# A change to a kernel

A Trainium2 kernel in raw Bass. Each change is traced through the code before it is run; then its result is given, and at the end why.

## The inputs

From the reference program:

~~~python
D_MODEL = 2048
BATCH = 1
SEQ = 256
DEPTH = 1
EPS = 1e-6
NSA_HEAD_DIM = 128
NSA_HEADS = D_MODEL // 256
NSA_KV_GROUPS = 2
NSA_HPG = NSA_HEADS // NSA_KV_GROUPS
NSA_WIDTH = NSA_HEADS * NSA_HEAD_DIM
NSA_KV_WIDTH = NSA_KV_GROUPS * NSA_HEAD_DIM
CMP_BLOCK = 32
CMP_STRIDE = 16
SLC_BLOCK = 64
SLC_TOPK = 16
WINDOW = 512
Q_BLOCK = 128
SEL_BIG = 1e6
RWKV_HEAD_DIM = 64
RWKV_HEADS = D_MODEL // 128
RWKV_WIDTH = RWKV_HEADS * RWKV_HEAD_DIM
W_RANK = 64
A_RANK = 64
G_RANK = 160
LNX_EPS = 64e-5
NSA_COLS = NSA_WIDTH + 6 * NSA_KV_WIDTH + 3 * NSA_HEADS
RWKV_COLS = 3 * RWKV_WIDTH + W_RANK + A_RANK + G_RANK
IN_COLS = NSA_COLS + RWKV_COLS
MIX_WIDTH = NSA_WIDTH + RWKV_WIDTH
MEM_TOKENS = 256
MEM_HEADS = 4
MEM_HEAD_DIM = D_MODEL // MEM_HEADS
N_GROUPS = 4
EXPERTS_PER_GROUP = 8
N_EXPERTS = N_GROUPS * EXPERTS_PER_GROUP
TOP_K_INNER = 2
EXPERT_FF = 256
kernel_name = "hymba_nsa_rwkv7_hiermoe_layer"
~~~

The reference program's inputs, by name, type and shape:

~~~text
x: float32 [1, 256, 2048]
mem: float32 [1, 256, 2048]
ln1_g: float32 [1, 2048]
w_in: float32 [1, 2048, 5944]
cmp_pos_k: float32 [1, 32, 128]
cmp_w1_k: float32 [1, 4096, 128]
cmp_w2_k: float32 [1, 128, 128]
cmp_pos_v: float32 [1, 32, 128]
cmp_w1_v: float32 [1, 4096, 128]
cmp_w2_v: float32 [1, 128, 128]
nsa_norm_g: float32 [1, 1024]
rwkv_mu: float32 [1, 3360]
rwkv_w0: float32 [1, 1024]
rwkv_w_up: float32 [1, 64, 1024]
rwkv_a0: float32 [1, 1024]
rwkv_a_up: float32 [1, 64, 1024]
rwkv_g_up: float32 [1, 160, 1024]
rwkv_k_k: float32 [1, 1024]
rwkv_k_a: float32 [1, 1024]
rwkv_r_k: float32 [1, 16, 64]
rwkv_lnx_g: float32 [1, 1024]
rwkv_lnx_b: float32 [1, 1024]
w_out: float32 [1, 2048, 2048]
ln_mem_g: float32 [1, 2048]
ln2_g: float32 [1, 2048]
wq_mem: float32 [1, 2048, 2048]
wk_mem: float32 [1, 2048, 2048]
wv_mem: float32 [1, 2048, 2048]
wo_mem: float32 [1, 2048, 2048]
ln3_g: float32 [1, 2048]
router_group_w: float32 [1, 2048, 4]
router_group_b: float32 [1, 4]
router_expert_w: float32 [1, 2048, 32]
router_expert_b: float32 [1, 32]
moe_w_gate: float32 [1, 32, 2048, 256]
moe_w_up: float32 [1, 32, 2048, 256]
moe_w_down: float32 [1, 32, 256, 2048]
lnf_g: float32 [2048]
~~~

## The kernel

This version passes the check below. Parts that the changes do not touch are left out, as marked.

~~~python
from contextlib import ExitStack
import concourse.bass as bass
from concourse import mybir
F32 = mybir.dt.float32
F32R = mybir.dt.float32r
I32 = mybir.dt.int32
ALU = mybir.AluOpType
ACT = mybir.ActivationFunctionType
AX = mybir.AxisListType
P = 128
T, D = 256, 2048
NT = T // P
NC = D // P
# ... lines 14 to 16 left out
CMP, STRIDE = 32, 16
NCMP = (T - CMP) // STRIDE + 1
KAPPA = 0.6065306597126334
# ... lines 20 to 25 stand in the diff
MH, MHD = 4, 512
NGR, EPG, NE, FF = 4, 8, 32, 256
CAP = P
UC = 256
RING = 4
# ... lines 31 to 38 left out
    def at(self, key):
        return self.sem, self.value[key]
    def mark(self, key):
        assert self.steps[self.n] == key, (self.steps[self.n], key)
        self.n += 1
        return self.sem, 1
def decoder_layer(nc, x_in, mem, ln1_g, w_in, cmp_pos_k, cmp_w1_k, cmp_w2_k, cmp_pos_v, cmp_w1_v,
# ... lines 46 to 50 left out
    with ctx:
        def sem(name):
            return ctx.enter_context(nc.semaphore(name))
        ARENA = 52992
        FIXED = 25280
        arenas = [ctx.enter_context(nc.sbuf_tensor("arena_fixed", [P, FIXED], F32)),
                  ctx.enter_context(nc.sbuf_tensor("arena_phases", [P, ARENA - FIXED], F32))]
# ... lines 58 to 64 left out
            def take(self, *dims):
                n = 1
                for d in dims:
                    n *= d
                assert self.at + n <= self.end, (self.at, n, self.end)
                k = int(self.at >= FIXED)
                assert k or self.at + n <= FIXED
                v = arenas[k][:, self.at - k * FIXED:self.at + n - k * FIXED]
                self.at += n
                if len(dims) == 1:
                    return v
                names = "abcde"[:len(dims)]
                kw = {c: d for c, d in zip(names[1:], dims[1:])}
                return v.rearrange(f"p ({' '.join(names)}) -> p {' '.join(names)}", **kw)
        UN = NC * UC
        fixed = Region(0, FIXED)
        ring = fixed.take(RING, UN)
        hT_at = fixed.at
        hT = fixed.take(NC, T)
        concat_at = fixed.at
        concatT = fixed.take(NC, T)
        ident = fixed.take(P)
# ... lines 87 to 93 stand in the diff
        maskc = fixed.take(2, 16)
        biasc = fixed.take(2, 16)
# ... lines 96 to 98 left out
        r1 = Region(start, ARENA)
        qT = r1.take(NH, T)
        kvc = r1.take(4, T)
# ... lines 102 to 110 stand in the diff
        wad = r1.take(2, T)
        gds = r1.take(2, T)
# ... lines 113 to 134 stand in the diff
        keep2 = r2.at
        biasw = r2.take(2, T)
# ... lines 137 to 172 left out
        r5.at = -(-r5.at // 8) * 8
# ... lines 174 to 181 left out
        G = take_over("gather_onehots", NT, P)
# ... lines 183 to 225 left out
        bank = [ctx.enter_context(nc.psum_tensor(f"bank{i}", [P, 512], F32)) for i in range(8)]
        def b2(i, n=2):
            return bank[i][:, :].rearrange("p (a b) -> p a b", a=n)
# ... lines 229 to 236 left out
        def rkv(g):
            for j in range(3):
                units.append((("rkv", g, j), win, R0 + j * RW + g * UC))
        rkv(0)
# ... lines 241 to 243 left out
        nsa_col.update({("kc", 0): 1024, ("vc", 0): 1280, ("ks", 0): 1536, ("vs", 0): 1792,
                        ("kw", 0): 2048, ("vw", 0): 2304})
# ... lines 246 to 255 stand in the diff
        units.append(("mem", "mem", 0))
        wkm = wk_mem[0].rearrange("(c p) n -> p c n", p=P)
# ... lines 258 to 285 left out
        dve_self, act_self, pool_self = sem("dve_self"), sem("act_self"), sem("pool_self")
# ... lines 287 to 299 left out
        pool_c = Progress(sem("pool_constants"), ["clear", "ident", "masks", "nsa", "moe"])
        pe_c = Progress(sem("pe_params"), ["prm"])
        dve_c = Progress(sem("dve_params"), ["prm", "mixm", "gds"])
        act_c = Progress(sem("act_params"), ["tm"])
# ... lines 304 to 329 stand in the diff
        dve_n = Progress(sem("dve_norm"), [k for n in NORMS for k in
                                           [(n, "var"), (n, "xn")] + [(n, "out", f) for f in range(fills[n])]]
# ... lines 332 to 342 left out
        act_a = Progress(sem("act_nsa"), ["hc", "th"] + [
# ... lines 344 to 376 left out
        def freed(u):
# ... lines 378 to 380 left out
            if key == "mem":
                return pe_n.at(("nm", 7))
# ... lines 383 to 389 stand in the diff
        def flat(ap):
            return ap.rearrange("p a b -> p (a b)")
        block = ctx.enter_context(nc.Block())
        @block.sync
        def _(sp):
            def load(u):
# ... lines 396 to 401 left out
                dst = unit_kc(s)
                if key in ("x", "mem"):
                    src = (x_in if key == "x" else mem)[0].rearrange("(t p) d -> p t d", p=P)
                    dst = slot(s).rearrange("p (t d) -> p t d", t=NT)
                elif key in ("w1k", "w1v"):
                    w1 = (cmp_w1_k if key == "w1k" else cmp_w1_v)[0]
                    src = w1.rearrange("(l d) f -> d l f", d=HD)
                    dst = slot(s).rearrange("p (l f) -> p l f", l=CMP)
                elif key == "misc":
                    sp.dma_start(dst[:, :, P:2 * P], win[:, :, R0 + 3 * RW:R0 + 3 * RW + P]).then_inc(s_gl[0], 16)
                    src, dst = win[:, :, R0 + 3 * RW + P:R0 + 3 * RW + 2 * P], dst[:, :, 0:P]
                elif key == "misc2":
                    sp.dma_start(dst[:, :, 0:24], win[:, :, 2560:2584]).then_inc(s_gl[1], 16)
                    src, dst = win[:, :, R0 + 3 * RW + 256:R0 + 3 * RW + 288], dst[:, :, 32:64]
                else:
                    src = wcols(src, c0)
                sp.dma_start(dst, src).then_inc(ring_full[s], 16)
# ... lines 419 to 423 left out
            for w, r, n in rows:
                src = (rwkv_r_k[0].rearrange("(a b) d -> a (b d)", b=2) if w is None
                       else w[0].rearrange("(a b) -> a b", b=P))
                sp.dma_start(tA[r:r + n, 0, 0:P], src).then_inc(s_prm, 16)
# ... lines 428 to 432 left out
            sp.dma_start(tB[28:60, 0, 0:P], cmp_pos_k[0]).then_inc(s_prm, 16)
            sp.dma_start(tB[60:92, 0, 0:P], cmp_pos_v[0]).then_inc(s_prm, 16)
# ... lines 435 to 527 left out
        def _(pe):
            def project(u, m):
                key = units[u][0]
                b, s, half, c = bank[order[u] % 2], u % RING, m // NC, m % NC
# ... lines 532 to 576 left out
            pe.wait_ge(*pool_c.at("ident"))
            pe.transpose(bank[2][:, 0:P], tA[:, 0, 0:P], ident)
            pe.transpose(bank[2][:, P:2 * P], tB[:, 0, 0:P], ident).then_inc(*pe_c.mark("prm"))
            norm_transposes("n1", x_slot, 8)
            pe.wait_ge(*dve_n.at(("n1", "out", 7)))
            for u in range(1, fill_of[0][0]):
                for m in range(2 * NC):
# ... lines 584 to 601 stand in the diff
                              start=True, stop=True)
                for pi in range(2):
                    mm = pe.matmul(bank[3][:, pi * T:pi * T + T], aup[0:64, pi * P:pi * P + P], wad[0:64, 1, :],
                                   start=True, stop=True)
                mm.then_inc(*pe_rw.mark(("wa", g)))
                gap()
                pe.wait_ge(*dve_rw.at(("kx2", g)))
                pe.matmul(bank[4][:, :], bd64, tG.rearrange("p a b -> p (a b)"), start=True, stop=True)\
# ... lines 610 to 706 stand in the diff
                pe.matmul(bank[6][:, :], bd64, tA.rearrange("p a b -> p (a b)"), start=True, stop=True)\
                  .then_inc(*pe_rw.mark(("mean", g)))
                gap()
# ... lines 710 to 720 stand in the diff
            pe.wait_ge(*pool_a.at("blk"))
            for i, key in enumerate(("w1k", "w1v")):
# ... lines 723 to 972 left out
        def _(act):
# ... lines 974 to 983 left out
            def copy_out(u):
# ... lines 985 to 995 left out
                elif key[0] == "rkv":
                    act.wait_ge(*(dve_rw.at(("mix", key[1] - 1)) if key[1] else dve_c.at("mixm")))
                    ins = nc.scalar.copy(zraw[:, 2 * key[2]:2 * key[2] + 2, 1:T + 1], b2(i))
                else:
                    j = key[1]
                    if key[0] == "mv":
                        dst = vm[:, :, j * UC:j * UC + UC]
                    elif key[0] in ("vs", "vw"):
                        dst = vsw[:, ("vs", "vw").index(key[0])]
                    else:
                        into, at = {"q": (qT, 2 * j), "mk": (kmT, 2 * j), "kc": (kvc, 0), "vc": (kvc, 2),
                                    "ks": (ksw, 0), "kw": (ksw, 2)}[key[0]]
                        dst = into[:, at:at + 2, :]
# ... lines 1009 to 1012 left out
            act.wait_ge(*pool_c.at("masks"))
# ... lines 1014 to 1018 left out
            A(gds[:, 0, :], z[:, 0, :], ACT.Tanh, scale=0.5)
            A(gds[0:32, 1, :], z[0:32, 3, :], ACT.Tanh, scale=0.5).then_inc(*act_c.mark("tm"))
            for u in first[2:]:
# ... lines 1022 to 1034 stand in the diff
                    ins = A(tB[:, pi, :], b2(3)[:, pi, :], ACT.Tanh, bias=prm2[:, ca:ca + 1], scale=0.5)
                ins.then_inc(*act_rw.mark(("th", g)))
                gap()
                act.wait_ge(*dve_rw.at(("D", g)))
                A(flat(tE), flat(tD), ACT.Exp, scale=-KAPPA)
                A(flat(tH), flat(tD), ACT.Exp, scale=KAPPA)
                A(flat(tA), flat(tA), ACT.Exp, scale=-KAPPA)
                A(em, tC.rearrange("p a (c t) -> p a c t", t=CH)[:, :, :, CH // 2 - 1], ACT.Exp, scale=-KAPPA)\
                    .then_inc(*act_rw.mark(("exp", g)))
                act.wait_ge(*dve_rw.at(("ssm", g)))
# ... lines 1045 to 1073 stand in the diff
                A(flat(tG), flat(tG), ACT.Sqrt).then_inc(*act_rw.mark(("sq2", g)))
                gap(32 * len(fl))
            act.wait_ge(*dve_rw.at(("out", NGRP - 1)))
            act.wait_ge(*full(index["mem"]))
            sumsq("nm", mem_slot, D, flat(kmT)[:, 0:D])
# ... lines 1079 to 1083 left out
            A(hc3[:, :, 0:2 * NCMP], hc2[:, :, 0:2 * NCMP], ACT.Tanh, scale=0.7978845608028654)\
                .then_inc(*act_a.mark("th"))
# ... lines 1086 to 1091 left out
            for i in range(NHT + 2):
# ... lines 1093 to 1105 left out
                if 0 < i <= NHT:
# ... lines 1107 to 1113 left out
                    nc.scalar.copy(t_[0:NCMP, 4, :], bank[6][0:NCMP, 0:P]).then_inc(*act_a.mark(("t", i - 1)))
                    gap2(FILL2)
                if i > 1:
                    h, tt = HT[i - 2]
                    act.wait_ge(*pe_a.at(("o", i - 2)))
                    nc.scalar.copy(ya[:, tt, h * P:h * P + P], bank[7][:, 0:P]).then_inc(*act_a.mark(("o", i - 2)))
# ... lines 1120 to 1249 left out
        def _(dve):
# ... lines 1251 to 1305 left out
            shift_mix([z[0:32, 3, :]], 3, 1, 32, c_mu + 27, tC).then_inc(*dve_c.mark("mixm"))
            dve.wait_ge(*act_c.at("tm"))
            V.tensor_scalar(gds[0:32, 1, :], gds[0:32, 1, :], 0.5, 0.5, ALU.mult, ALU.add)
            V.tensor_scalar(gds[:, 0, :], gds[:, 0, :], 0.5, 0.5, ALU.mult, ALU.add).then_inc(*dve_c.mark("gds"))
            dve.wait_ge(*pool_c.at("masks"))
            for g in range(NGRP):
                for j in range(3):
                    dve.wait_ge(*act_proj.at(index[("rkv", g, j)]))
# ... lines 1314 to 1316 left out
                ins.then_inc(*dve_rw.mark(("mix", g)))
                dve.wait_ge(*dve_rw.at(("mix", g)))
                zr, zk, zv = z[:, 0:2, :], z[:, 2:4, :], z[:, 4:6, :]
# ... lines 1320 to 1322 left out
                V.tensor_tensor(tG, tF, tF, ALU.mult).then_inc(*dve_rw.mark(("kx2", g)))
                dve.wait_ge(*act_rw.at(("th", g)))
# ... lines 1325 to 1332 left out
                V.tensor_tensor(tA, tD, tA, ALU.subtract).then_inc(*dve_rw.mark(("D", g)))
                dve.wait_ge(*pe_rw.at(("ss", g)))
                V.tensor_scalar(flat(tG), bank[4][:, :], 1e-24, None, ALU.max).then_inc(*dve_rw.mark(("ssm", g)))
                dve.wait_ge(*act_rw.at(("sq1", g)))
                link(V.reciprocal(flat(tG), flat(tG)))
                link(V.tensor_tensor(tF, tF, tG, ALU.mult))
                for pi in range(2):
                    ins = V.tensor_scalar(tG[:, pi, :], tB[:, pi, :], col(c_ka + 2 * g + pi),
                                          prm2[:, 16 + 2 * g + pi:17 + 2 * g + pi], ALU.mult, ALU.add)
                link(ins)
                link(V.tensor_tensor(tG, tG, zk, ALU.mult))
                for pi in range(2):
# ... lines 1345 to 1378 stand in the diff
                        if lv > 1:
# ... lines 1380 to 1395 stand in the diff
                            dve.wait_ge(*dve_rw.at(("S", g, c - 1)))
                            link(V.tensor_tensor(S[:, c % 2], S[:, c % 2], Pc, ALU.add))
                        V.tensor_tensor(S[:, (c + 1) % 2], S[:, c % 2] if c else Pc, f_, ALU.mult)\
                            .then_inc(*dve_rw.mark(("S", g, c)))
                dve.wait_ge(*pe_rw.at(("mean", g)))
                link(V.scalar_tensor_tensor(out=flat(tB), in0=bank[6][:, :], scalar=-1.0 / CH, in1=flat(tA),
# ... lines 1402 to 1408 stand in the diff
                link(V.tensor_tensor(tB, tB, tG, ALU.mult))
                for pi in range(2):
                    ins = V.tensor_scalar(tB[:, pi, :], tB[:, pi, :], col(c_lg + 2 * g + pi), col(c_lb + 2 * g + pi),
# ... lines 1412 to 1418 stand in the diff
            hcv, hc2v, hc3v = (t[:, :, 0:2 * NCMP] for t in (hc, hc2, hc3))
            dve.wait_ge(*act_a.at("hc"))
# ... lines 1421 to 1424 left out
            dve.wait_ge(*act_a.at("th"))
# ... lines 1426 to 1429 left out
            V.tensor_copy(flat(vcmp)[0:NCMP], bank[5][0:NCMP, 0:2 * P]).then_inc(*dve_a.mark("kcmp"))
# ... lines 1431 to 1689 left out
            norm("nf", x, x, D, gain=lnf).then_inc(*dve_n.mark(("nf", "out")))
        @block.gpsimd
        def _(pool):
            link = Chain(pool, pool_self)
            G_ = nc.gpsimd
            def select(ap, op, base, pattern, ch, fill=0.0):
                return G_.affine_select(out=ap, in_=ap, compare_op=op, fill=fill, base=base, pattern=pattern,
                                        channel_multiplier=ch)
            G_.memset(tA[:, 0, 0:P], 0.0)
            G_.memset(tB[:, 0, 0:P], 0.0).then_inc(*pool_c.mark("clear"))
# ... lines 1700 to 1731 stand in the diff
                link(G_.memset(biasc[:, tt, :], 0.0))
# ... lines 1733 to 1749 stand in the diff
                for g in range(NG):
                    kv = kvc[:, 2 * i + g, :].rearrange("p (m r) -> p m r", r=STRIDE)
                    for lh in range(2):
                        o = blk[:, i, lh * 16:lh * 16 + 16, g * NCMP:g * NCMP + NCMP].rearrange("p l c -> p c l")
                        c0 = (c_posk, c_posv)[i] + lh * 16
                        ins = G_.tensor_tensor(o, kv[:, lh:lh + NCMP, :], bc(prm[:, c0:c0 + 16].unsqueeze(1), NCMP, 16),
# ... lines 1756 to 1760 left out
            G_.tensor_copy(biasw[:, 0, 0:1], biasw[:, 0, 0:1]).then_inc(*pool_c.mark("nsa"))
# ... lines 1762 to 1771 left out
            select(strictU, ALU.is_gt, 0, [[1, P]], -1).then_inc(*pool_c.mark("moe"))
# ... lines 1773 to 1775 left out
            def onehots(n):
                if n is None:
                    G_.tensor_copy(ccol, comb[:, :, 0:EPG])
                    G_.tensor_copy(pcol, posm[:, :, 0:1]).then_inc(pool_mc, 1)
                    pool.wait_ge(pool_mc, 1)
                else:
# ... lines 1782 to 1784 left out
                    G_.tensor_copy(pcol, posm[:, :, bass.ds(n, 1)]).then_inc(pool_mc, 1)
# ... lines 1786 to 1819 left out
~~~

## The check

Each version is built for the chip and then run in the instruction-level simulator with its race detector on. The run must end, and the outputs must be finite and agree with the reference within bounds. A version can fail by a data race, a semaphore race, a deadlock, NaN or inf, wrong values, a read of memory that it has not written, or a refusal by the build. The simulator fills memory that was never written with NaN and refuses most reads of bytes that still belong to an earlier tile.

## Change 1, to the kernel above

~~~diff
--- before.py
+++ after.py
@@ -20,6 +20,7 @@
 LNX_EPS = 64e-5
 CH = 64
 NCH = T // CH
+HEADS = (slice(0, CH), slice(CH, 2 * CH))
 NGRP = 4
 NSA_COLS = 2584
 RW = 1024
@@ -87,7 +88,6 @@
         bd64 = fixed.take(P)
         prm = fixed.take(2 * P)
         prm2 = fixed.take(25)
-        hm = fixed.take(4)
         rms_s = fixed.take(2)
         rms_r = fixed.take(2)
         gates = fixed.take(2, 24)
@@ -102,9 +102,9 @@
         ksw = r1.take(4, T)
         vsw = r1.take(2, NT, 256)
         nsa_end = r1.at
-        M2 = r1.take(2, P)
-        MTk = r1.take(6, P)
-        M0 = r1.take(P)
+        masks = r1.take(9, CH)
+        M2, MTk, M0 = masks[:, 0:2], masks[:, 2:8], masks[:, 8]
+        id64 = r1.take(CH)
         reset = r1.take(T)
         zraw = r1.take(6, T + 1)
         z = r1.take(6, T)
@@ -113,22 +113,23 @@
         wup = r1.take(256)
         aup = r1.take(256)
         gup = r1.take(2, 256)
-        tA, tB, tC, tD, tE, tF, tG, tH, tI = (r1.take(2, T) for _ in range(9))
+        temps = r1.take(9, 2, T)
+        tA, tB, tC, tD, tE, tF, tG, tH, tI = (temps[:, i] for i in range(9))
+        wide = temps[:, 3:6].rearrange("p a b c -> p (a b c)")[:, 0:9 * P].rearrange("p (k n) -> p k n", n=P)
         fac = r1.take(2, 4)
         em = r1.take(2, 4)
-        CR = r1.take(2, 2, 2, T)
+        CR = r1.take(2, 2, T)
         BK = r1.take(2, 2, T)
-        BKt = r1.take(2, 2, 2, P)
-        Vh = r1.take(2, 2, 2, P)
-        AK = r1.take(2, 4, 2, P)
-        AB = r1.take(2, 4, 2, P)
-        XI = concatT[:, 0:4, :].rearrange("p (a b) (c d) -> p a (b c) d", a=2, c=2)
-        XT = concatT[:, 4:8, :].rearrange("p (a b) (c d) -> p a (b c) d", a=2, c=2)
-        AM = r1.take(2, 4, P)
-        Ps = BK.rearrange("p a b (c d) -> p a (b c) d", c=2)
+        BKt = r1.take(NCH, 2, 2, CH)
+        Vt = r1.take(NCH, 2, CH)
+        AK = r1.take(2, 4, 2, CH)
+        AB = r1.take(2, 4, 2, CH)
+        X = r1.take(2, 2, 4, CH)
+        AM = r1.take(2, 4, CH)
+        Ps = r1.take(2, 4, CH)
         S = r1.take(2, 2, CH)
-        Zs = r1.take(4, CH)
-        Us = r1.take(4, CH)
+        Zs = r1.take(2, CH)
+        Us = r1.take(2, CH)
         r2 = Region(nsa_end, ARENA)
         kmT = r2.take(NC, T)
         vm = r2.take(NT, D)
@@ -246,10 +247,10 @@
         fill_of = []
         for g in range(NGRP):
             first = len(units)
+            if g + 1 < NGRP:
+                rkv(g + 1)
             for key in nsa_order[g]:
                 units.append((key, win, nsa_col[key]))
-            if g + 1 < NGRP:
-                rkv(g + 1)
             fill_of.append(list(range(first, len(units))))
         units.append(("w1k", "w1", 0))
         units.append(("w1v", "w1", 1))
@@ -304,26 +305,30 @@
         LV = range(1, 6)
         pe_rw = Progress(sem("pe_rwkv"), [
             k for g in range(NGRP) for k in
-            [("wa", g), ("ss", g), ("bon", g), ("tr", g), ("G", g, 0), ("G", g, 1)]
-            + [k for lv in LV for k in [("P", g, lv, 0), ("P", g, lv, 1), ("X", g, lv, 0), ("X", g, lv, 1)]]
-            + [k for c in range(NCH) for k in [("Z", g, c), ("U", g, c), ("Y", g, c)]]
+            [("wa", g), ("ss", g), ("bon", g), ("G", g, 0), ("G", g, 1), ("AK", g)]
+            + [k for lv in LV for k in [("P", g, lv, 0), ("P", g, lv, 1), ("X", g, lv, 0), ("X", g, lv, 1)]
+               + {1: [("trb", g)], 2: [("trv", g)]}.get(lv, [])]
+            + [k for c in range(NCH) for k in
+               [("Z", g, c), ("U", g, c)] + ([("S", g, c)] if c < NCH - 1 else []) + [("Y", g, c)]]
             + [("mean", g), ("g", g)]])
         act_rw = Progress(sem("act_rwkv"), [
             k for g in range(NGRP) for k in
-            [("th", g), ("exp", g), ("sq1", g), ("trb", g)]
-            + [("Ps", g, lv, tt) for lv in LV for tt in range(2)]
+            [("th", g), ("exp", g), ("sq1", g)]
+            + [k for lv in LV for k in [("Ps", g, lv, 0), ("Ps", g, lv, 1)]
+               + {1: [("trb", g)], 2: [("trv", g)]}.get(lv, [])]
             + [("Zs", g, c) for c in range(NCH)] + [("ys", g), ("sq2", g)]])
         dve_rw = Progress(sem("dve_rwkv"), [
             k for g in range(NGRP) for k in
-            [("mix", g), ("kx2", g), ("D", g), ("ssm", g), ("bon", g), ("hat", g), ("Vh", g), ("G", g, 0),
-             ("G", g, 1)]
+            [("mix", g), ("kx2", g), ("D", g), ("ssm", g), ("bon", g), ("hat", g), ("tI", g), ("G", g, 0),
+             ("G", g, 1), ("AK", g)]
             + [("X", g, lv, tt) for lv in LV for tt in range(2)]
             + [k for c in range(NCH) for k in
                ([("Us", g, c), ("S", g, c)] if c < NCH - 1 else [("Us", g, c)])]
             + [("yc", g), ("ve", g), ("out", g)]])
         pool_rw = Progress(sem("pool_rwkv"), [
             k for g in range(NGRP) for k in
-            [("X0", g, 0), ("X0", g, 1)] + [("AM", g, lv, tt) for lv in LV for tt in range(2)]])
+            [("X0", g, 0), ("AM", g, 1, 0), ("X0", g, 1), ("AM", g, 1, 1)]
+            + [("AM", g, lv, tt) for lv in LV if lv > 1 for tt in range(2)]])
         NORMS = ("n1", "nm", "na", "n2", "n3")
         fills = {k: (4 if k == "na" else 8) for k in NORMS}
         act_n = Progress(sem("act_norm"), [k for n in NORMS + ("nf",) for k in [(n, "sq"), (n, "sqrt")]])
@@ -383,7 +388,7 @@
             if key in ("w1k", "w1v"):
                 return pe_a.at("h")
             return pe_proj.at(u)
-        FILLS = [26, 4, 4, 4, 3, 3] + [2] * 20 + [2] * 12 + [4]
+        FILLS = [12, 28, 8, 5] + [1] * 20 + [2] * 12 + [5]
         FILL2 = 11
         def bc(ap, *shape):
             return ap.broadcast_to([ap.shape[0], *shape])
@@ -584,18 +589,16 @@
                     project(u, m)
             for g in range(NGRP):
                 fl = fill_of[g]
-                cur, at = [0], iter(FILLS)
+                cur, fills_at = [0], iter(FILLS)
                 def gap(n=None):
-                    n = next(at) if n is None else n
+                    n = next(fills_at) if n is None else n
                     for _ in range(n):
                         if cur[0] < 32 * len(fl):
                             u, m = fl[cur[0] // 32], cur[0] % 32
                             project(u, m)
                             cur[0] += 1
                 pe.wait_ge(s_up, 64 * (g + 1))
-                if g:
-                    pe.wait_ge(*dve_rw.at(("out", g - 1)))
-                else:
+                if g == 0:
                     pe.wait_ge(*act_c.at("tm"))
                 for pi in range(2):
                     pe.matmul(bank[2][:, pi * T:pi * T + T], wup[0:64, pi * P:pi * P + P], wad[0:64, 0, :],
@@ -610,97 +613,124 @@
                   .then_inc(*pe_rw.mark(("ss", g)))
                 gap()
                 pe.wait_ge(*dve_rw.at(("bon", g)))
-                pe.matmul(bank[5][:, :], bd64, tD.rearrange("p a b -> p (a b)"), start=True, stop=True)\
+                pe.matmul(bank[6][:, :], bd64, tD.rearrange("p a b -> p (a b)"), start=True, stop=True)\
                   .then_inc(*pe_rw.mark(("bon", g)))
                 gap()
+                def chunk(c):
+                    return slice(c * CH, c * CH + CH)
+                def pairs(tt):
+                    return [(k, 2 * tt + k // 2, k % 2) for k in range(4)]
                 pe.wait_ge(*dve_rw.at(("hat", g)))
                 for tt in range(NT):
-                    for pi in range(2):
-                        for j in range(2):
-                            pe.transpose(bank[6 + tt][:, (2 * pi + j) * P:(2 * pi + j) * P + P],
-                                         BK[:, j, pi, tt * P:tt * P + P], ident)
+                    for k, c, pi in pairs(tt):
+                        for r in HEADS:
+                            pe.matmul(b2(2 + 2 * tt, 4)[r, k, :].rearrange("p (a b) -> p a b", a=2),
+                                      BK[r, 0, pi, chunk(c)], CR[r, pi, :, chunk(c)], start=True, stop=True)
+                    for k, c, pi in pairs(tt):
+                        for r in HEADS:
+                            mm = pe.matmul(bank[5 + 2 * tt][r, k * CH:k * CH + CH], CR[r, pi, 0, chunk(c)],
+                                           BK[r, 0, pi, chunk(c)], start=True, stop=True)
+                    mm.then_inc(*pe_rw.mark(("G", g, tt)))
+                pe.wait_ge(*dve_rw.at(("tI", g)))
                 for tt in range(NT):
-                    for pi in range(2):
-                        mm = pe.transpose(bank[2][:, (2 * tt + pi) * P:(2 * tt + pi) * P + P],
-                                          z[:, 4 + pi, tt * P:tt * P + P], ident)
-                mm.then_inc(*pe_rw.mark(("tr", g)))
+                    for k, c, pi in pairs(tt):
+                        for r in HEADS:
+                            mm = pe.matmul(b2(3 + 3 * tt, 4)[r, k, :].rearrange("p (a b) -> p a b", a=2),
+                                           BK[r, 1, pi, chunk(c)], CR[r, pi, :, chunk(c)], start=True, stop=True)
+                mm.then_inc(*pe_rw.mark(("AK", g)))
                 gap()
-                for tt in range(NT):
-                    if tt == 0:
-                        pe.wait_ge(*dve_rw.at(("Vh", g)))
-                        pe.wait_ge(*act_rw.at(("trb", g)))
-                    else:
-                        pe.wait_ge(*dve_rw.at(("G", g, 0)))
-                    for j in range(2):
-                        for h in range(4):
-                            pi, q = divmod(h, 2)
-                            mm = pe.matmul(b2(2 + 2 * (1 - j) + pi)[:, q, :].rearrange("p (a b) -> p a b", a=2),
-                                           BK[:, j, pi, tt * P:tt * P + P], CR[:, pi, q, :, tt * P:tt * P + P],
-                                           start=True, stop=True)
-                    for h in range(4):
-                        pi, q = divmod(h, 2)
-                        mm = pe.matmul(bank[6][:, h * P:h * P + P], CR[:, pi, q, 0, tt * P:tt * P + P],
-                                       BK[:, 0, pi, tt * P:tt * P + P], start=True, stop=True)
-                    mm.then_inc(*pe_rw.mark(("G", g, tt)))
-                    gap()
                 for lv in LV:
                     for tt in range(NT):
                         pe.wait_ge(*pool_rw.at(("AM", g, lv, tt)))
                         if lv == 1:
-                            pe.wait_ge(*pool_rw.at(("X0", g, tt)))
-                            pe.wait_ge(*dve_rw.at(("G", g, 1)))
+                            pe.wait_ge(*dve_rw.at(("G", g, tt)))
                         else:
                             pe.wait_ge(*dve_rw.at(("X", g, lv - 1, tt)))
-                        for h in range(4):
-                            mm = pe.matmul(bank[2 + tt][:, h * P:h * P + P], AM[:, tt, h, :], XI[:, tt, h, :],
-                                           start=True, stop=True)
+                        for k in range(4):
+                            for r in HEADS:
+                                mm = pe.matmul(bank[2 + 2 * tt][r, k * CH:k * CH + CH], AM[r, tt, k, :],
+                                               X[r, tt, 0, k, :], start=True, stop=True)
                         mm.then_inc(*pe_rw.mark(("P", g, lv, tt)))
                         gap()
                     for tt in range(NT):
                         pe.wait_ge(*act_rw.at(("Ps", g, lv, tt)))
-                        for h in range(4):
+                        o = b2(5 + 2 * tt, 2)
+                        for k in range(4):
                             if lv < 5:
-                                pe.matmul(bank[4 + tt][:, h * P:h * P + P], XT[:, tt, h, :], Ps[:, tt, h, :],
-                                          start=True, stop=True)
-                            mm = pe.matmul(bank[6 + tt][:, h * P:h * P + P], Ps[:, tt, h, :], XT[:, tt, h, :],
-                                           start=True, stop=True)
+                                for r in HEADS:
+                                    pe.matmul(o[r, 0, k * CH:k * CH + CH], X[r, tt, 1, k, :], Ps[r, tt, k, :],
+                                              start=True, stop=True)
+                            for r in HEADS:
+                                mm = pe.matmul(o[r, 1, k * CH:k * CH + CH], Ps[r, tt, k, :], X[r, tt, 1, k, :],
+                                               start=True, stop=True)
                         mm.then_inc(*pe_rw.mark(("X", g, lv, tt)))
                         gap()
+                    if lv == 1:
+                        pe.wait_ge(*dve_rw.at(("AK", g)))
+                        for tt in range(NT):
+                            for k, c, pi in pairs(tt):
+                                for j in range(2):
+                                    for r in HEADS:
+                                        at = (2 * k + j) * CH
+                                        mm = pe.matmul(bank[3 + 3 * tt][r, at:at + CH], BK[r, j, pi, chunk(c)],
+                                                       ident[r, r], start=True, stop=True)
+                        mm.then_inc(*pe_rw.mark(("trb", g)))
+                    if lv == 2:
+                        pe.wait_ge(*act_rw.at(("trb", g)))
+                        for c in range(NCH):
+                            for pi in range(2):
+                                for r in HEADS:
+                                    at = (2 * c + pi) * CH
+                                    mm = pe.matmul(bank[3][r, at:at + CH], z[r, 4 + pi, chunk(c)], ident[r, r],
+                                               start=True, stop=True)
+                        mm.then_inc(*pe_rw.mark(("trv", g)))
                 for c in range(NCH):
-                    tt, half = divmod(c, 2)
+                    tt, c2 = divmod(c, 2)
                     Sc = S[:, c % 2]
-                    pe.wait_ge(*(dve_rw.at(("S", g, c - 1)) if c else dve_rw.at(("X", g, 5, 1))))
-                    for h in range(4):
-                        pi, q = divmod(h, 2)
-                        o = bank[2][:, h * CH:h * CH + CH]
+                    if c:
+                        pe.wait_ge(*dve_rw.at(("S", g, c - 1)))
+                    else:
+                        pe.wait_ge(*dve_rw.at(("X", g, 5, 1)))
+                        pe.wait_ge(*act_rw.at(("trv", g)))
+                    for pi in range(2):
                         if c:
-                            pe.matmul(o, CR[:, pi, q, 0, tt * P:tt * P + P], Sc[:, pi, :], start=True, stop=False)
-                        mm = pe.matmul(o, AK[:, tt, h, 0, :], Vh[:, half, tt, pi, q * CH:q * CH + CH],
-                                       start=c == 0, stop=True)
+                            for r in HEADS:
+                                pe.matmul(bank[2][r, pi * CH:pi * CH + CH], CR[r, pi, 0, chunk(c)], Sc[r, pi, :],
+                                          start=True, stop=False)
+                        for r in HEADS:
+                            mm = pe.matmul(bank[2][r, pi * CH:pi * CH + CH], AK[r, tt, 2 * c2 + pi, 0, :],
+                                           Vt[r, c, pi, :], start=c == 0, stop=True)
                     mm.then_inc(*pe_rw.mark(("Z", g, c)))
                     gap()
                     pe.wait_ge(*act_rw.at(("Zs", g, c)))
-                    for h in range(4):
-                        mm = pe.matmul(bank[3][:, h * CH:h * CH + CH], XT[:, tt, h, :], Zs[:, h, :],
-                                       start=True, stop=True)
+                    for pi in range(2):
+                        for r in HEADS:
+                            mm = pe.matmul(bank[3][r, pi * CH:pi * CH + CH], X[r, tt, 1, 2 * c2 + pi, :], Zs[r, pi, :],
+                                           start=True, stop=True)
                     mm.then_inc(*pe_rw.mark(("U", g, c)))
                     gap()
                     pe.wait_ge(*dve_rw.at(("Us", g, c)))
                     if c < NCH - 1:
-                        for h in range(4):
-                            pi, q = divmod(h, 2)
-                            o = bank[4][q * CH:q * CH + CH, pi * CH:pi * CH + CH]
-                            pe.matmul(o, BKt[:, tt, pi, 0, q * CH:q * CH + CH], Us[:, h, :], start=True, stop=False)
-                            pe.matmul(o, BKt[:, tt, pi, 1, q * CH:q * CH + CH],
-                                      Vh[:, half, tt, pi, q * CH:q * CH + CH], start=False, stop=True)
-                    for h in range(4):
-                        pi, q = divmod(h, 2)
-                        o = bank[5][q * CH:q * CH + CH, pi * T + c * CH:pi * T + c * CH + CH]
-                        pe.matmul(o, Us[:, h, :], AB[:, tt, h, 1, half * CH:half * CH + CH], start=True, stop=False)
+                        for pi in range(2):
+                            for r in HEADS:
+                                pe.matmul(bank[4][r, pi * CH:pi * CH + CH], BKt[r, c, pi, 0, :], Us[r, pi, :],
+                                          start=True, stop=False)
+                            for r in HEADS:
+                                mm = pe.matmul(bank[4][r, pi * CH:pi * CH + CH], BKt[r, c, pi, 1, :], Vt[r, c, pi, :],
+                                               start=False, stop=True)
+                        mm.then_inc(*pe_rw.mark(("S", g, c)))
+                    for pi in range(2):
+                        at = pi * T + c * CH
+                        for r in HEADS:
+                            pe.matmul(bank[7][r, at:at + CH], Us[r, pi, :], AB[r, tt, 2 * c2 + pi, 1, :],
+                                      start=True, stop=False)
                         if c:
-                            pe.matmul(o, Sc[:, pi, :], CR[:, pi, q, 1, c * CH:c * CH + CH], start=False, stop=False)
-                        mm = pe.matmul(o, Vh[:, half, tt, pi, q * CH:q * CH + CH],
-                                       AK[:, tt, h, 1, half * CH:half * CH + CH], start=False, stop=True)
+                            for r in HEADS:
+                                pe.matmul(bank[7][r, at:at + CH], Sc[r, pi, :], CR[r, pi, 1, chunk(c)],
+                                          start=False, stop=False)
+                        for r in HEADS:
+                            mm = pe.matmul(bank[7][r, at:at + CH], Vt[r, c, pi, :], AK[r, tt, 2 * c2 + pi, 1, :],
+                                           start=False, stop=True)
                     mm.then_inc(*pe_rw.mark(("Y", g, c)))
                     gap()
                 pe.wait_ge(*act_rw.at(("ys", g)))
@@ -710,11 +740,11 @@
                 pe.wait_ge(*dve_rw.at(("yc", g)))
                 if g == 0:
                     pe.wait_ge(*dve_c.at("gds"))
-                pe.matmul(bank[7][:, :], bd64, tC.rearrange("p a b -> p (a b)"), start=True, stop=True)
+                pe.matmul(bank[4][:, :], bd64, tC.rearrange("p a b -> p (a b)"), start=True, stop=True)
                 for pi in range(2):
-                    pe.matmul(bank[3][:, pi * T:pi * T + T], gup[:, 0, pi * P:pi * P + P], gds[:, 0, :],
+                    pe.matmul(bank[5][:, pi * T:pi * T + T], gup[:, 0, pi * P:pi * P + P], gds[:, 0, :],
                               start=True, stop=False)
-                    mm = pe.matmul(bank[3][:, pi * T:pi * T + T], gup[0:32, 1, pi * P:pi * P + P], gds[0:32, 1, :],
+                    mm = pe.matmul(bank[5][:, pi * T:pi * T + T], gup[0:32, 1, pi * P:pi * P + P], gds[0:32, 1, :],
                                    start=False, stop=True)
                 mm.then_inc(*pe_rw.mark(("g", g)))
                 gap(32 * len(fl))
@@ -1022,13 +1052,15 @@
                 copy_out(u)
             for g in range(NGRP):
                 fl = fill_of[g]
-                cur, at = [0], iter(FILLS)
+                cur, fills_at = [0], iter(FILLS)
                 def gap(n=None):
-                    n = next(at) if n is None else n
+                    n = next(fills_at) if n is None else n
                     old, cur[0] = cur[0], min(cur[0] + n, 32 * len(fl))
                     for j in range(old // 32, cur[0] // 32):
                         copy_out(fl[j])
                 act.wait_ge(*pe_rw.at(("wa", g)))
+                if g:
+                    act.wait_ge(*dve_rw.at(("out", g - 1)))
                 for pi in range(2):
                     cw, ca = 2 * g + pi, 8 + 2 * g + pi
                     A(tA[:, pi, :], b2(2)[:, pi, :], ACT.Tanh, bias=prm2[:, cw:cw + 1], scale=0.5)
@@ -1045,29 +1077,34 @@
                 A(flat(tG), flat(tG), ACT.Sqrt).then_inc(*act_rw.mark(("sq1", g)))
                 gap()
                 gap()
-                act.wait_ge(*pe_rw.at(("tr", g)))
-                for tt in range(NT):
-                    ins = nc.scalar.copy(BKt[:, tt].rearrange("p a b c -> p (a b c)"), bank[6 + tt][:, :])
-                ins.then_inc(*act_rw.mark(("trb", g)))
-                gap()
-                gap()
                 gap()
                 for lv in LV:
                     for tt in range(NT):
                         act.wait_ge(*pe_rw.at(("P", g, lv, tt)))
-                        nc.scalar.copy(flat(Ps[:, tt]), bank[2 + tt][:, :]).then_inc(*act_rw.mark(("Ps", g, lv, tt)))
+                        nc.scalar.copy(Ps[:, tt].rearrange("p a b -> p (a b)"), bank[2 + 2 * tt][:, 0:T])\
+                            .then_inc(*act_rw.mark(("Ps", g, lv, tt)))
                         gap()
+                    if lv == 1:
+                        act.wait_ge(*pe_rw.at(("trb", g)))
+                        for tt in range(NT):
+                            ins = nc.scalar.copy(BKt[:, 2 * tt:2 * tt + 2].rearrange("p a b c d -> p (a b c d)"),
+                                                 bank[3 + 3 * tt][:, :])
+                        ins.then_inc(*act_rw.mark(("trb", g)))
+                    if lv == 2:
+                        act.wait_ge(*pe_rw.at(("trv", g)))
+                        nc.scalar.copy(Vt.rearrange("p a b c -> p (a b c)"), bank[3][:, :])\
+                            .then_inc(*act_rw.mark(("trv", g)))
                     gap()
                     gap()
                 for c in range(NCH):
                     act.wait_ge(*pe_rw.at(("Z", g, c)))
-                    nc.scalar.copy(flat(Zs), bank[2][:, 0:T]).then_inc(*act_rw.mark(("Zs", g, c)))
+                    nc.scalar.copy(flat(Zs), bank[2][:, 0:P]).then_inc(*act_rw.mark(("Zs", g, c)))
                     gap()
                     gap()
                     if c < NCH - 1:
                         gap()
                 act.wait_ge(*pe_rw.at(("Y", g, NCH - 1)))
-                nc.scalar.copy(flat(tA), bank[5][:, :]).then_inc(*act_rw.mark(("ys", g)))
+                nc.scalar.copy(flat(tA), bank[7][:, :]).then_inc(*act_rw.mark(("ys", g)))
                 gap()
                 gap()
                 act.wait_ge(*dve_rw.at(("ve", g)))
@@ -1345,34 +1382,28 @@
                     ins = V.scalar_tensor_tensor(out=tD[:, pi, :], in0=zr[:, pi, :], scalar=col(c_rk + 2 * g + pi),
                                                  in1=tG[:, pi, :], op0=ALU.mult, op1=ALU.mult)
                 ins.then_inc(*dve_rw.mark(("bon", g)))
-                for q in range(2):
-                    V.scalar_tensor_tensor(out=CR[:, :, q, 0, :], in0=tF, scalar=hm[:, 2 + q:3 + q], in1=tA,
-                                           op0=ALU.mult, op1=ALU.mult)
-                    V.scalar_tensor_tensor(out=CR[:, :, q, 1, :], in0=zr, scalar=hm[:, q:q + 1], in1=tE,
-                                           op0=ALU.mult, op1=ALU.mult)
+                V.scalar_tensor_tensor(out=CR[:, :, 0, :], in0=tF, scalar=-1.0, in1=tA, op0=ALU.mult, op1=ALU.mult)
+                V.tensor_tensor(CR[:, :, 1, :], zr, tE, ALU.mult)
                 link(V.tensor_tensor(tB, tF, tB, ALU.mult))
                 V.tensor_tensor(BK[:, 0], tB, tH, ALU.mult)
                 V.tensor_tensor(BK[:, 1], tG, tH, ALU.mult)
                 V.tensor_tensor(fac[:, :, 0:NCH - 1], tE.rearrange("p a (c t) -> p a c t", t=CH)[:, :, 0:NCH - 1, CH - 1],
                                 em[:, :, 1:NCH], ALU.mult).then_inc(*dve_rw.mark(("hat", g)))
                 dve.wait_ge(*pe_rw.at(("bon", g)))
-                V.tensor_tensor(tI, b2(5), zv, ALU.mult)
-                dve.wait_ge(*pe_rw.at(("tr", g)))
-                for half in range(2):
-                    ins = V.tensor_scalar(Vh[:, half].rearrange("p a b c -> p (a b c)"), bank[2][:, :],
-                                          hm[:, half:half + 1], None, ALU.mult)
-                ins.then_inc(*dve_rw.mark(("Vh", g)))
-                m2_ = bc(flat(M2).unsqueeze(1), 2, 2 * P)
+                V.tensor_tensor(tI, b2(6), zv, ALU.mult).then_inc(*dve_rw.mark(("tI", g)))
+                m2_ = bc(flat(M2).unsqueeze(1), 4, P)
+                def masked(dst, b):
+                    return V.tensor_tensor(dst.rearrange("p a b c -> p a (b c)"), b2(b, 4), m2_, ALU.mult)
                 for tt in range(NT):
                     dve.wait_ge(*pe_rw.at(("G", g, tt)))
-                    for pi in range(2):
-                        for dst, b in ((AK, 2 + pi), (AB, 4 + pi)):
-                            V.tensor_tensor(dst[:, tt, 2 * pi:2 * pi + 2].rearrange("p a b c -> p a (b c)"), b2(b),
-                                            m2_, ALU.mult)
-                    link(V.tensor_tensor(XI[:, tt], b2(6, 4), bc(M0.unsqueeze(1), 4, P), ALU.mult))
-                    V.tensor_tensor(XI[:, tt], XI[:, tt], bc(ident.unsqueeze(1), 4, P), ALU.add)\
+                    masked(AB[:, tt], 2 + 2 * tt)
+                    link(V.tensor_tensor(X[:, tt, 0], b2(5 + 2 * tt, 8)[:, 0:4, :], bc(M0.unsqueeze(1), 4, CH), ALU.mult))
+                    V.tensor_tensor(X[:, tt, 0], X[:, tt, 0], bc(id64.unsqueeze(1), 4, CH), ALU.add)\
                         .then_inc(*dve_rw.mark(("G", g, tt)))
-                dve.wait_ge(*dve_rw.at(("G", g, 1)))
+                dve.wait_ge(*pe_rw.at(("AK", g)))
+                masked(AK[:, 0], 3)
+                masked(AK[:, 1], 6).then_inc(*dve_rw.mark(("AK", g)))
+                dve.wait_ge(*dve_rw.at(("AK", g)))
                 for lv in LV:
                     for tt in range(NT):
                         dve.wait_ge(*pe_rw.at(("X", g, lv, tt)))
@@ -1380,16 +1411,17 @@
                             dve.wait_ge(*dve_rw.at(("X", g, lv - 1, tt)))
                         else:
                             dve.wait_ge(*pool_rw.at(("X0", g, tt)))
+                        o = X[:, tt].rearrange("p a b c -> p a (b c)")
                         if lv < 5:
-                            V.tensor_tensor(XI[:, tt], XI[:, tt], b2(4 + tt, 4), ALU.add)
-                        V.tensor_tensor(XT[:, tt], XT[:, tt], b2(6 + tt, 4), ALU.add)\
-                            .then_inc(*dve_rw.mark(("X", g, lv, tt)))
+                            ins = V.tensor_tensor(o, o, b2(5 + 2 * tt), ALU.add)
+                        else:
+                            ins = V.tensor_tensor(o[:, 1], o[:, 1], b2(5 + 2 * tt)[:, 1], ALU.add)
+                        ins.then_inc(*dve_rw.mark(("X", g, lv, tt)))
                 for c in range(NCH):
                     dve.wait_ge(*pe_rw.at(("U", g, c)))
-                    V.tensor_scalar(flat(Us), bank[3][:, 0:T], hm[:, c % 2:c % 2 + 1], None, ALU.mult)\
-                        .then_inc(*dve_rw.mark(("Us", g, c)))
+                    V.tensor_copy(flat(Us), bank[3][:, 0:P]).then_inc(*dve_rw.mark(("Us", g, c)))
                     if c < NCH - 1:
-                        dve.wait_ge(*pe_rw.at(("Y", g, c)))
+                        dve.wait_ge(*pe_rw.at(("S", g, c)))
                         Pc = bank[4][:, 0:2 * CH].rearrange("p (a b) -> p a b", a=2)
                         f_ = bc(fac[:, :, c:c + 1], 2, CH)
                         if c:
@@ -1402,7 +1434,7 @@
                                             op0=ALU.mult, op1=ALU.add))
                 V.tensor_tensor(tC, tB, tB, ALU.mult).then_inc(*dve_rw.mark(("yc", g)))
                 dve.wait_ge(*pe_rw.at(("g", g)))
-                V.tensor_scalar(flat(tG), bank[7][:, :], 1.0 / CH, LNX_EPS, ALU.mult, ALU.add)\
+                V.tensor_scalar(flat(tG), bank[4][:, :], 1.0 / CH, LNX_EPS, ALU.mult, ALU.add)\
                     .then_inc(*dve_rw.mark(("ve", g)))
                 dve.wait_ge(*act_rw.at(("sq2", g)))
                 link(V.reciprocal(flat(tG), flat(tG)))
@@ -1412,7 +1444,7 @@
                                           ALU.mult, ALU.add)
                 link(ins)
                 link(V.tensor_tensor(tB, tB, tI, ALU.add))
-                V.tensor_tensor(concatT[:, 8 + 2 * g:10 + 2 * g, :], tB, b2(3), ALU.mult)\
+                V.tensor_tensor(concatT[:, 8 + 2 * g:10 + 2 * g, :], tB, b2(5), ALU.mult)\
                     .then_inc(*dve_rw.mark(("out", g)))
             norm("nm", mem_slot, mem_slot, D).then_inc(*dve_n.mark(("nm", "xn")))
             dve.wait_ge(*act_proj.at(last_in))
@@ -1700,32 +1732,31 @@
             link(G_.memset(ident, 0.0))
             link(select(ident, ALU.not_equal, 0, [[-1, P]], 1, fill=1.0))
             G_.memset(zraw, 0.0).then_inc(*pool_c.mark("ident"))
+            strict, prev, lower = wide[:, 0:2], wide[:, 2:8], wide[:, 8]
             bds = {}
             for k, B in enumerate((2, 4, 8, 16, 32, 64)):
-                m = bd64 if B == CH else MTk[:, k, :]
+                m = bd64 if B == CH else prev[:, k, :]
                 link(G_.memset(m, 1.0))
                 v = m.rearrange("p (n b) -> p n b", b=B)
                 link(select(v, ALU.is_ge, 0, [[-B, P // B], [0, B]], 1))
                 link(select(v, ALU.is_ge, B - 1, [[B, P // B], [0, B]], -1))
                 bds[B] = m
             for j in range(2):
-                link(G_.tensor_copy(M2[:, j, :], bd64))
-                link(select(M2[:, j, :], ALU.is_gt if j == 0 else ALU.is_ge, 0, [[1, P]], -1))
-            link(G_.tensor_copy(M0, bds[2]))
-            link(select(M0, ALU.is_gt, 0, [[-1, P]], 1))
-            link(G_.tensor_copy(MTk[:, 5, :], bd64))
+                link(G_.tensor_copy(strict[:, j, :], bd64))
+                link(select(strict[:, j, :], ALU.is_gt if j == 0 else ALU.is_ge, 0, [[1, P]], -1))
+            link(G_.tensor_copy(lower, bds[2]))
+            link(select(lower, ALU.is_gt, 0, [[-1, P]], 1))
+            link(G_.tensor_copy(prev[:, 5, :], bd64))
             for k in range(5, 0, -1):
-                link(G_.tensor_tensor(MTk[:, k, :], MTk[:, k, :], MTk[:, k - 1, :], ALU.subtract))
+                link(G_.tensor_tensor(prev[:, k, :], prev[:, k, :], prev[:, k - 1, :], ALU.subtract))
             for k in range(6):
-                link(select(MTk[:, k, :], ALU.is_gt, 0, [[1, P]], -1))
+                link(select(prev[:, k, :], ALU.is_gt, 0, [[1, P]], -1))
+            for r in HEADS:
+                G_.tensor_copy(masks[r], wide[r, :, r])
+                link(G_.tensor_copy(id64[r], ident[r, r]))
             link(G_.memset(reset, 1.0))
             rv = reset.rearrange("p (c t) -> p c t", t=CH)
             link(select(rv, ALU.not_equal, 0, [[0, NCH], [1, CH]], 0))
-            for j in range(2):
-                v = hm[:, 2 * j:2 * j + 2]
-                link(G_.memset(v, 1.0 - 2 * j))
-                link(select(hm[:, 2 * j:2 * j + 1], ALU.is_ge, CH - 1, [[0, 1]], -1))
-                link(select(hm[:, 2 * j + 1:2 * j + 2], ALU.is_ge, -CH, [[0, 1]], 1))
             for tt in range(NT):
                 link(G_.memset(maskc[:, tt, :], 1.0))
                 link(select(maskc[:, tt, :], ALU.is_ge, tt * P - CMP + 1, [[-STRIDE, 16]], 1))
@@ -1733,17 +1764,18 @@
                 link(select(biasc[:, tt, :], ALU.is_ge, tt * P - CMP + 1, [[-STRIDE, 16]], 1, fill=BIG))
             G_.tensor_copy(maskc[:, 0, 15:16], maskc[:, 0, 15:16]).then_inc(*pool_c.mark("masks"))
             for g in range(NGRP):
+                def level(lv, tt):
+                    return G_.tensor_tensor(AM[:, tt], AB[:, tt, :, 0, :], bc(MTk[:, lv, :].unsqueeze(1), 4, CH), ALU.mult)
                 for tt in range(NT):
                     pool.wait_ge(*dve_rw.at(("G", g, tt)))
-                    link(G_.tensor_tensor(XT[:, tt], AB[:, tt, :, 0, :], bc(MTk[:, 0, :].unsqueeze(1), 4, P), ALU.mult))
-                    G_.tensor_tensor(XT[:, tt], XT[:, tt], bc(ident.unsqueeze(1), 4, P), ALU.add)\
+                    link(G_.tensor_tensor(X[:, tt, 1], AB[:, tt, :, 0, :], bc(MTk[:, 0, :].unsqueeze(1), 4, CH), ALU.mult))
+                    G_.tensor_tensor(X[:, tt, 1], X[:, tt, 1], bc(id64.unsqueeze(1), 4, CH), ALU.add)\
                         .then_inc(*pool_rw.mark(("X0", g, tt)))
-                for lv in LV:
+                    level(1, tt).then_inc(*pool_rw.mark(("AM", g, 1, tt)))
+                for lv in LV[1:]:
                     for tt in range(NT):
-                        if lv > 1:
-                            pool.wait_ge(*pe_rw.at(("P", g, lv - 1, tt)))
-                        G_.tensor_tensor(AM[:, tt], AB[:, tt, :, 0, :], bc(MTk[:, lv, :].unsqueeze(1), 4, P), ALU.mult)\
-                            .then_inc(*pool_rw.mark(("AM", g, lv, tt)))
+                        pool.wait_ge(*pe_rw.at(("P", g, lv - 1, tt)))
+                        level(lv, tt).then_inc(*pool_rw.mark(("AM", g, lv, tt)))
             pool.wait_ge(*dve_rw.at(("out", NGRP - 1)))
             pool.wait_ge(*act_proj.at(last_in))
             for i in range(2):
~~~

### Trace

1. Hunks in diff order.
   - Constants: adds `HEADS`. Arena: drops `hm`; 64-wide `masks`, `id64`, `temps`, `wide`; CR, BKt, Vt, AK, AB, X, AM, Ps, Zs, Us reshaped; XI/XT leave `concatT`.
   - Units: `rkv(g + 1)` goes before the NSA units of group g.
   - Progress lists: "tr"/"Vh" go; "AK", "tI", "trb", "trv" and a PE "S" arrive; Pool order changes. `FILLS` changes.
   - PE: the wait on `("out", g - 1)` goes; 64-row matmuls per half; banks 2 to 7 reassigned; S marked before Y.
   - ACT: waits for `out` of g-1 before the tanh; copies moved into levels 1 and 2; Zs is 128 wide; ys from bank 7.
   - DVE: new masks, joint X add, plain Us copy; the state update waits on PE "S" instead of "Y"; banks 4 and 5 at the tail.
   - Pool: masks built in `wide` and copied down; X0 and AM level 1 interleaved.

2. Space. Masks go from 256+768+128 = 1152 words to 576+64 = 640. CR goes 2048 to 1024, AK and AB halve, Vt is 512 against 1024. X adds 1024 and Ps 512. The total shrinks. `wide` needs 9*128 = 1152 words of the 1536 in tD to tF. Lines 96 to 98, which place `start`, are left out; no finding rests on them.

3. Constants. `G_.tensor_copy(masks[r], wide[r, :, r])` keeps partitions 64..127 with columns 64..127, so both halves hold their own 64x64 block. `id64[r]` comes from `ident[r, r]`. Both precede the "masks" mark, and DVE and ACT wait for "masks" before the group loop. DVE temporaries used before that are mostly on left-out lines; the printed one is tC, outside tD..tF.

4. Gap counts. PE: after wa, ss, bon and AK make 4, the levels 5*4 = 20, the chunks 4*3 = 12, mean 1: 37. `FILLS` has 4+20+12+1 = 37. ACT: th 1, then three after sq1, 20 in the levels, 3+3+3+2 in the chunks, 2 after ys: 37. The rename to `fills_at` keeps the new local `at` out of the closure. Unit 0 ends in gap 2 (12+28 = 40), where ACT already stands after sq1; unit 1 ends at 64, the eleventh level gap, whose PE side needs only Ps(3,0), already issued by ACT. No cycle shows.

5. Marks. PE per group: wa, ss, bon, G0, G1, AK, then P0, P1, X0, X1 per level with trb after level 1 and trv after level 2. Chunks give Z, U, S (c<3), Y. Each matches its list. Pool's X0(0), AM(1,0), X0(1), AM(1,1) matches too.

6. Does removing the PE wait on `out` leave anything open at the start of g+1? Bank 2 was last read by the Zs copy and bank 3 by the Us copy; PE waited on both for c=3. Bank 5 is read by `out`, and its next write follows `("hat", g+1)`, later in DVE order. tA and tB are guarded by the new ACT wait. This holds.

7. Banks in the body. AK writes bank 6 after `("tI", g)` and bank 3 after hat, which follows th. P goes to banks 2 and 4 after `("G", g, tt)`, whose mark follows the AB read. X goes to banks 5 and 7, read by the same DVE marks. trb reuses 3 and 6 after DVE "AK"; trv reuses 3 after ACT "trb"; U(0) reuses 3 after ACT "trv". Y uses bank 7 after X(5,1). Each reuse has a wait.

8. Half matmuls. Row and column tiles are (0,0) and (64,64), so the two writes land in different quadrants. The Trainium skill puts the zero region of a first matmul at bank × quadrants written. In Z, S and Y each pi finishes its sums in a half before the next start there, so no partial sum loses its bits.

9. Level update. `o[:, 1]` at level 5 matches PE leaving `o[r, 0]` unwritten for lv=5. X index 1 is made by Pool under X0; PE reads it after Ps, which follows P, which waited on AM(1,tt), later than X0 in Pool's order.

10. State update. The old wait was `("Y", g, c)`; the new one is `("S", g, c)`. What did the old wait cover besides bank 4? PE sets `Sc = S[:, c % 2]` and, after `mm.then_inc(*pe_rw.mark(("S", g, c)))`, issues `pe.matmul(bank[7][r, at:at + CH], Sc[r, pi, :], CR[...], ...)` when c > 0.

11. By hand.
   - c=0: DVE waits S(0) and writes only `S[:, 1]` from Pc; PE's Y(0) skips the Sc matmuls. No clash.
   - c=1: PE has Sc = S[:, 1]. DVE waits PE S(1), then `dve_rw` S(0), its own mark, already met. It then runs the unchanged line `V.tensor_tensor(S[:, c % 2], S[:, c % 2], Pc, ALU.add)`, which writes S[:, 1] in place. PE's Y(1) matmuls, issued after the S(1) increment, read S[:, 1].
   - c=2: the same with S[:, 0].
   - c=3: no update.

12. Could another wait close it? Between the S(1) mark and Y(1), PE waits for nothing from DVE on this pair, and DVE waits for nothing from Y(1). The earlier Us wait precedes both. The engines run independently, ordered only by semaphores, so the read and the write of S[:, 1] are unordered. If the add lands first, Y(1) uses S plus Pc. This occurs for c=1 and c=2 in every group.

13. The tail. The write to `S[:, (c + 1) % 2]` at c=1 hits S[:, 0], last read by chunk 0, where no Sc read exists. At c=2 it hits S[:, 1], last read by Y(1), which precedes the awaited S(2) on PE. Only the in-place add is exposed.

14. Weighing. Build checks, marks, gaps and banks hold on the printed lines. The in-place add on S beside the Y(c) reads is unordered on every schedule and would be met first in group 0, chunk 1; wrong values would only be its consequence. The forecast is a data race reported by the detector.

Verdict before the run: it fails with a data race (chance of passing: 4 in 100).

### Result

The version failed with a data race.

~~~text
RaceCondition: Single-core race (core 0)
WRITE(arena_phases) without proper synchronization with prior op READ(arena_phases) which is PE instruction #682, but this WRITE is only synchronized with PE instructions through #679.
Prior Instruction I-1209 :  PE Matmult out=[dt.float32@bank7_set+64:[[512, 64], [1, 64]]] in=[dt.float32@arena_phases_set+16086:[[27712, 64], [1, 64]], dt.float32@arena_phases_set+23574:[[27712, 64], [1, 64]]] start_tensor_calc=False stop_tensor_calc=False tile_size=(64, 64) tile_position=(0, 0) 
Current Instruction I-8122 : DVE TensorTensor wait:S[dve_rwkv]>=22 out=[dt.float32@arena_phases_set+23574:[[27712, 128], [1, 128]]] in=[dt.float32@arena_phases_set+23574:[[27712, 128], [1, 128]], dt.float32@bank4_set:[[512, 128], [1, 128]]] op=AluOpType.add  update:S[dve_self]++1
~~~

## Trying a fix

Steps 10 to 12 found it. READ #682 is `Sc[r, pi, :]` of Y(1): bank7+64 is pi=0, c=1, lower half. The wait covers #679, which carries the S(1) mark. The WRITE is the in-place add at arena_phases+23574; `dve_rwkv` 22 is S(0).

~~~diff
--- before.py
+++ after.py
@@ -1427,6 +1427,6 @@
                         if c:
                             dve.wait_ge(*dve_rw.at(("S", g, c - 1)))
-                            link(V.tensor_tensor(S[:, c % 2], S[:, c % 2], Pc, ALU.add))
-                        V.tensor_tensor(S[:, (c + 1) % 2], S[:, c % 2] if c else Pc, f_, ALU.mult)\
+                            link(V.tensor_tensor(S[:, (c + 1) % 2], S[:, c % 2], Pc, ALU.add))
+                        V.tensor_tensor(S[:, (c + 1) % 2], S[:, (c + 1) % 2] if c else Pc, f_, ALU.mult)\
                             .then_inc(*dve_rw.mark(("S", g, c)))
                 dve.wait_ge(*pe_rw.at(("mean", g)))
~~~

The sum now goes to the other half of S, last read by Y(c-1), which PE finishes before S(c). The half that Y(c) reads is only read, and the wait on S stays. `link` orders add and multiply; no space or mark count changes. The remaining risk is a fault hidden after chunk 1 of group 0: later groups, or phases that reuse the region on left-out lines. Chance of passing: 84 in 100.

The patched version passed the check.

The pass confirms that the add raced with the Y reads and shows no second fault; the patched version was not run on a chip. The patch cures the fault and gives up nothing of the change. Waiting on `("Y", g, c)` again would also do, but loses the earlier update. The forecast's "last read by Y(c-1)" is false for c=1: Y(0) reads no S; the last PE reader of that half is Y(2) of the previous group, if any.

## Why change 1 failed

The deciding rule comes from the message and the Trainium skill's overview: engines are ordered only by semaphores, and unsynchronised access is a real hazard. Before the change, the wait on `("Y", g, c)` protected the in-place add, since that mark follows every state read of the chunk. A chip can be harmed too; how often the add would win there was not measured.

The trace in hindsight. Steps 10 to 12 decided it, and the message confirms them. Step 13 has one false phrase: `S[:, 0]` at c=1 is "last read by chunk 0". Chunk 0 makes no S read, as the step itself adds; in later groups the last PE reader is Y(2) of the previous group, finished before the new group's S(1). Its result that only the in-place add is exposed stands, and the patched version, which moves that add to the other half, supports it. Recounting the 37 gaps, the marks and the mask space gives the trace's figures. The patched version also settles the outcome of steps 2 to 9 as far as the check goes, including step 2's `start` on left-out lines.

To carry over. When a wait is moved to an earlier mark to start an update sooner, list every access the old mark covered that the update can conflict with, not only the bank the new mark reports. An in-place update of a double-buffered state needs every read of the old value in that half to be ordered before it, by this wait or by another one.
